# A change to a kernel

A Trainium2 kernel in Tile. Each change is traced through the code before it is run; then its result is given, and at the end why.

## The inputs

From the reference program:

~~~python
D_MODEL = 1024
BATCH = 1
SEQ = 1024
DEPTH = 1
DEC_BATCH = 1
DEC_SEQ = 256
PAST_LEN = 128
GRID_W = 64
N_HEADS = 8
HEAD_DIM = 64
ATTN_WIDTH = N_HEADS * HEAD_DIM
CONV_WIDTH = D_MODEL - ATTN_WIDTH
WIN_H_MAX = 8
WIN_W = 16
Q_COL_BLOCK = 16
K_COL_BLOCK = Q_COL_BLOCK + WIN_W
D_FF = 2816
PROJ_WIDTH = 3 * ATTN_WIDTH + 3 * CONV_WIDTH + 2 * D_MODEL
DEEPNORM_ALPHA = (2 * DEPTH) ** 0.25
DEEPNORM_BETA = (8 * DEPTH) ** -0.25
LN_EPS = 1e-5
kernel_name = 'hybrid_natten_shortconv_deepnorm_encoder'
_first_inputs = setup_inputs
_narrow_inputs = setup_inputs
~~~

The reference program's inputs, by name, type and shape:

~~~text
x_prompt: float32 [1, 1024, 1024]
x_sample: float32 [1, 256, 1024]
w_in: float32 [1, 1024, 5120]
b_in: float32 [1, 5120]
attn_rpb: float32 [1, 8, 15, 31]
sc_conv_w: float32 [1, 3, 512]
sc_conv_b: float32 [1, 512]
w_br_attn: float32 [1, 512, 1024]
w_br_conv: float32 [1, 512, 1024]
w_o: float32 [1, 1024, 1024]
b_o: float32 [1, 1024]
ln1_g: float32 [1, 1024]
ln1_b: float32 [1, 1024]
ffn_w_up: float32 [1, 1024, 5632]
ffn_b_up: float32 [1, 5632]
ffn_conv_w: float32 [1, 3, 5632]
ffn_conv_b: float32 [1, 5632]
ffn_w_down: float32 [1, 2816, 1024]
ffn_b_down: float32 [1, 1024]
ln2_g: float32 [1, 1024]
ln2_b: float32 [1, 1024]
~~~

## The kernel

This version passes the check below. Parts that the changes do not touch are left out, as marked.

~~~python
import math
from contextlib import ExitStack
import concourse.bass as bass
import concourse.tile as tile
from concourse import mybir
from concourse._compat import with_exitstack
from concourse.masks import make_identity
F32 = mybir.dt.float32
F32R = mybir.dt.float32r
BF16 = mybir.dt.bfloat16
AF = mybir.ActivationFunctionType
ALU = mybir.AluOpType
PSUM = bass.MemoryType.PSUM
DRAM = bass.MemoryType.DRAM
P = 128
D = 1024
NK = D // P
SEQS = (1024, 256)
T = sum(SEQS)
TP = SEQS[0]
NT = T // P
FFT = 22
NP = 4
ALPHA = 2.0 ** 0.25
EPS = 1e-5
QSCALE = 64 ** -0.5
BIG = 3.0e38
LAG_T, LAG_V = 5, 7
CHUNKS = ((0, 512), (512, 512), (1024, 256))
PARTS = (slice(0, TP), slice(TP, T))
V_BIN, V_BUP, V_CW, V_CB, V_SW, V_SB, V_G1, V_B1 = 0, 40, 84, 216, 260, 272, 276, 284
NV = 292
@with_exitstack
def encoder_kernel(ctx: ExitStack, tc: tile.TileContext, a: dict, y_prompt, y_sample):
    nc = tc.nc
    def pool(name, side="left", bufs=1, space=None):
        kw = {} if space is None else {"space": space}
        if space is None:
            kw["side"] = side
        return tc.alloc_tile_pool(name=name, bufs=bufs, reuse_waits="tile", **kw)
    ET = mybir.EngineType
    HALF, HT = T // 2, NT // 2
    const = pool("const")
    dram = ctx.enter_context(tc.tile_pool(name="dram", bufs=1, space=DRAM))
    def passes(out, ops, first=True, last=True):
        n = len(ops)
        for i, (l, r) in enumerate(ops):
            nc.tensor.matmul(out, lhsT=l, rhs=r, start=(first and i == 0), stop=(last and i == n - 1))
    def block_view(t, cs):
        if cs.start < TP:
            return t[:, :TP].rearrange("p (r c q) -> p c r q", r=16, c=8)[:, cs.start // P:cs.stop // P]
        return t[:, TP:T].rearrange("p (r c q) -> p c r q", r=4, c=8)
    def blocked(ap, cs):
        return ap.rearrange("p (c r q) -> p c r q", q=8, r=16 if cs.start < TP else 4)
    def diff(dst, p, q):
        nc.vector.tensor_tensor(dst, p, q, ALU.subtract)
    def split2(hi, lo, src):
        nc.scalar.copy(hi, src)
        diff(lo, src, hi.bitcast(F32))
    def split3(x, k, src):
        split2(*(o[:, k, :].rearrange("p (t c) -> p t c", c=P) for o in x), src)
    ORDER = (1, 2, 6, 7, 4, 5, 3)
    class Sevens:
        def __init__(self, seq, st, xops, uw, src, raw_tile, sum_tile, c_tile):
            self.seq, self.st, self.xops, self.uw, self.src = seq, st, xops, uw, src
            self.raw_tile, self.sum_tile, self.c_tile = raw_tile, sum_tile, c_tile
            self.pos = {ip: n for n, ip in enumerate(seq)}
            self.pairs = 1 + max(i for i, _ in seq)
            self.raws, self.sums, self.wops, self.slots, self.c, self.later = {}, {}, {}, {}, ({}, {}), {}
            self.done = set()
        def at_slot(self, n, f):
            self.later.setdefault(n, []).append(f)
        def run_slot(self, n):
            todo = self.later.get(n, [])
            while todo:
                todo.pop(0)()
        def load(self, i, g):
            if i < self.pairs:
                self.raws[i, g] = self.raw_tile(i, g)
                nc.sync.dma_start(out=self.raws[i, g], in_=self.src(i, g))
        def blocks(self, i):
            return [self.raws[i, g][:, c * 512:(c + 1) * 512] for g in range(2) for c in range(2)]
        def sums_a(self, i):
            if i < self.pairs:
                a11, a12, a21, a22 = self.blocks(i)
                self.sums[i] = self.sum_tile(i)
                nc.gpsimd.tensor_tensor(self.sums[i], a21, a22, ALU.add)
                nc.gpsimd.tensor_tensor(a21, a11, a21, ALU.subtract)
        def weights(self, n):
# ... lines 90 to 93 left out
            a11, a12, a21, a22 = self.blocks(i)
            src = {1: a11, 2: a12, 6: a11, 7: a21, 4: a22, 5: self.sums.get(i), 3: a22}[p]
            wh, wl = self.wops[n] = [self.uw.tile([P, 512], F32R, tag=tag, name=tag, bufs=3) for tag in ("uh", "ul")]
            split2(wh, wl, src)
            if p == 1:
                if i not in self.sums:
                    self.sums_a(i)
                nc.gpsimd.tensor_tensor(a11, self.sums[i], a11, ALU.subtract)
            if p == 4:
                nc.gpsimd.tensor_tensor(a22, a12, a11, ALU.subtract)
# ... lines 104 to 106 left out
        def product(self, n):
            ps = self.st[n % 4 // 2].tile([P, 2, 512], F32, tag="st", name="ps_x7")
            (wh, wl), (xh, xl) = self.wops.pop(n), self.xops[self.seq[n][1]]
            for h in range(2):
                xs = slice(h * 320, (h + 1) * 320)
                passes(ps[:, h, :320], [(l[:, k * P:(k + 1) * P], r[:, k, xs])
                                        for k in range(4) for l, r in ((wh, xh), (wh, xl), (wl, xh))])
            self.slots[n] = ps[:, :, :320]
        def evict(self, n):
            i, p = self.seq[n]
            ps = self.slots.pop(n)
            if p in (1, 7):
                self.c[p == 7][i] = self.c_tile(i, int(p == 7))
            e1, o1, e2, o2 = (c[i][:, h * HALF:(h + 1) * HALF].rearrange("p (b c) -> p b c", b=2) if i in c else None
                              for c in self.c for h in range(2))
            if p == 1:
                nc.scalar.copy(o1, ps)
            for d, q in {1: (), 2: ((e1, o1),), 6: ((o1, o1),), 7: ((o2, o1),), 4: ((e2, o2),), 5: ((o2, o2), (o1, o1)),
                         3: ((o1, o1),)}[p]:
                nc.vector.tensor_tensor(d, ps, q, ALU.add)
# ... lines 127 to 135 left out
    warm = vp.tile([P, 512], BF16, name="warm")
    nc.vector.memset(warm, 0.0)
    wps = pa.tile([P, 512], F32, tag="pa", name="ps_w")
    for n in range(8):
        nc.tensor.matmul(wps, lhsT=warm[:, :P], rhs=warm, start=True, stop=True)
    def pair_of(p, pl):
        return [p.tile([P, 4, HALF], F32R, name=f"x{part}{pl}") for part in "hl"]
# ... lines 143 to 145 left out
    for tag in ("uh", "ul"):
        uw.tile([P, 512], F32R, tag=tag, name=tag, bufs=3)
    def up_tile(tag, dt=F32):
        return up.tile([P, T], dt, tag=tag, name=tag, bufs={"c0": 2, "c1": 1, "o": 3, "wr": 2}[tag])
# ... lines 150 to 152 left out
    def xblock(k, h):
        return xr[k][:, h * HALF:(h + 1) * HALF].rearrange("p (t c) -> p t c", c=P)
    def load_x(k):
        raw = vp.tile([P, 512], F32, tag="raw", name="wvraw", bufs=2)
        wv[k] = [vp.tile([P, 512], F32R, name=f"wv{part}{k}") for part in "hl"]
        cuts = {0: (0, 256, HALF, T), 4: (0, HALF, T)}.get(k, (0, T))
        for c0, c1 in zip(cuts, cuts[1:]):
            nc.sync.dma_start(out=xr[k][:, c0:c1], in_=a["xT"][k * P:(k + 1) * P, c0:c1])
            if c0 == 0:
                nc.sync.dma_start(out=raw, in_=a["w_v"][k * P:(k + 1) * P, :])
            for b0, b1 in ((c0, c1),) if c1 - c0 < T else ((0, HALF), (HALF, T)):
                h = b0 // HALF
                hi, lo = (o[:, k % 4, b0 - h * HALF:b1 - h * HALF] for o in xops[plain[k // 4, h]])
                split2(hi, lo, xr[k][:, b0:b1])
                if b0 == 0:
                    split2(*wv[k], raw)
    def differ(k):
        b11, b12, b21, b22 = (xblock(k + r, h) for r in (0, 4) for h in range(2))
        diff(b12, b12, b11)
        diff(b22, b22, b12)
        diff(b11, b22, b11)
        diff(b21, b21, b22)
        split3(xops[6], k, b22)
    def v_mm(ps, t, k):
        (xh, xl), c = xops[plain[k // 4, t // HT]], slice(t % HT * P, (t % HT + 1) * P)
        passes(ps, [(xh[:, k % 4, c], wv[k][0]), (xl[:, k % 4, c], wv[k][0]), (xh[:, k % 4, c], wv[k][1])],
               first=(k == 0), last=(k == NK - 1))
    NPAIR = 18
    TILES = ([(j, 4 + j) for j in range(NP)] + [(12, 20), (13, 21), (16, 17), (14, 22), (15, 23), (18, 19)] +
# ... lines 182 to 184 left out
    pr7 = Sevens(seq, st, xops, uw, lambda i, g: a["w_in"][TILES[i][g]],
                 lambda i, g: uw.tile([P, 1024], F32, tag=f"ur{g}", name="ur", bufs=2),
                 lambda i: uw.tile([P, 512], F32, tag="us", name="us"),
                 lambda i, g: up_tile(f"c{g}"))
    v_dram = dram.tile([NT, P, 512], F32, name="v_dram")
    ps = {t: pa.tile([P, 512], F32, tag="pa", name="ps_v") for t in range(8)}
    KPAIRS = (0, 4, 1, 5, 2, 6, 3, 7)
    for n, k in enumerate(KPAIRS):
        load_x(k)
        for t in range(8):
# ... lines 195 to 200 left out
    vec = const.tile([P, NV], F32, name="vec")
    nc.sync.dma_start(out=vec, in_=a["vecs"])
    ident = const.tile([P, P], F32, name="ident")
    make_identity(nc, ident)
    def v(i):
        return vec[:, i:i + 1]
    qb = const.tile([P, NP], F32, name="qb")
# ... lines 208 to 211 left out
    t44 = const.tile([P, 2 * FFT], F32, name="t44")
    nw2 = const.tile([P, 2 * FFT], F32, name="nw2")
# ... lines 214 to 223 left out
    def wd_tile():
        return wdp.tile([P, 2, 512], F32, tag="wd", name="wd", bufs=2)
    vts = {}
    def v_out(t):
        vts[t // 2] = vts.get(t // 2) or wd_tile()
        vt = vts[t // 2][:, t % 2]
        nc.scalar.copy(vt, ps[t])
        nc.sync.dma_start(out=v_dram[t], in_=vt)
    for t in range(8):
        v_out(t)
    pr7.weights(2)
    for t in range(8, NT):
        ps[t] = pa.tile([P, 512], F32, tag="pa", name="ps_v")
# ... lines 237 to 246 left out
    qk_dram = dram.tile([2 * NP, 3, 2, 64, T], F32, name="qk_dram")
    yc_dram = dram.tile([NP, P, T], F32, name="yc_dram")
    sg_dram = dram.tile([2, NK, P, T], F32, name="sg_dram")
    cvs = {}
    def shift_add(c, src, w0, w2, seqs=(0, 1)):
        for j in seqs:
            s, n = j * TP, SEQS[j]
            nc.vector.scalar_tensor_tensor(c[:, s + 1:s + n], src[:, s:s + n - 1], w0, c[:, s + 1:s + n], ALU.mult, ALU.add)
            nc.vector.scalar_tensor_tensor(c[:, s:s + n - 1], src[:, s + 1:s + n], w2, c[:, s:s + n - 1], ALU.mult, ALU.add)
    def bias(f):
        return v(V_BIN + f)
    def post_qk(j, e):
        def begin(g):
            c = pr7.c[g][j]
            if g == 0:
                nc.vector.tensor_scalar(c, c, -QSCALE, qb[:, j:j + 1], ALU.mult, ALU.add)
            else:
                nc.vector.tensor_scalar(c, c, bias(4 + j), None, ALU.add)
            hi = up_tile("o", F32R)
            nc.scalar.copy(hi, c)
            keep(hi, ((0, 0),) if g == 0 else ((1, 0), (1, 1)))
            pr7.at_slot(e + 2 - g, lambda: low(g, c, hi))
        def low(g, c, hi):
            lo = up_tile("o", F32R)
            diff(lo, c, hi.bitcast(F32))
            keep(lo, ((0, 1),) if g == 0 else ((2, 0), (2, 1)))
        def keep(x, places):
            for m, half in places:
                for hh in range(2):
                    nc.sync.dma_start(out=qk_dram[2 * j + hh, m, half], in_=x[hh * 64:hh * 64 + 64, :].bitcast(F32))
# ... lines 277 to 280 left out
        def product(part):
            u, gc = pr7.c[0][i], pr7.c[1][i]
            if part == 0:
                nc.scalar.activation(u, u, AF.Identity, bias=bias(12 + ct))
                nc.scalar.activation(gc, gc, AF.Identity, bias=bias(20 + ct))
                cu.append(up_tile("o"))
            cs = PARTS[part]
            nc.vector.tensor_tensor(block_view(cu[0], cs), blocked(gc[:, cs], cs), blocked(u[:, cs], cs), ALU.mult)
        def middle():
            cvs[ct] = up_tile("o")
            nc.scalar.activation(cvs[ct], cu[0], AF.Identity, bias=v(V_SB + ct), scale=v(V_SW + 4 + ct))
        def taps(j):
            shift_add(cvs[ct], cu[0], v(V_SW + ct), v(V_SW + 8 + ct), (j,))
        for n, f in ((0, lambda: product(0)), (1, lambda: product(1)), (1, middle), (2, lambda: taps(0)), (3, lambda: taps(1))):
            pr7.at_slot(e + n, f)
    def post_conv_out(i, ct, e):
        def begin(g):
            c = pr7.c[g][i]
            nc.scalar.activation(c, c, AF.Identity, bias=bias(16 + ct + g))
            for cs in PARTS:
                nc.vector.tensor_tensor(blocked(c[:, cs], cs), blocked(c[:, cs], cs), block_view(cvs[ct + g], cs), ALU.mult)
            nc.sync.dma_start(out=yc_dram[ct + g], in_=c)
        pr7.at_slot(e - 1, lambda: begin(1))
        pr7.at_slot(e + 1, lambda: begin(0))
    def post_gates(i, e):
        def gate(g):
            c, f = pr7.c[g][i], TILES[i][g]
            nc.scalar.activation(c, c, AF.Sigmoid, bias=bias(f))
            nc.sync.dma_start(out=sg_dram[(f - 24) // NK, (f - 24) % NK], in_=c)
        pr7.at_slot(e - 1, lambda: gate(1))
        pr7.at_slot(e, lambda: gate(0))
    NS = len(seq)
    for i, (f, _) in enumerate(TILES):
        e = pr7.pos[i, 3] + 1
        if f < NP:
# ... lines 316 to 324 left out
    for p, n in ((7, 0), (4, 1), (5, 2)):
        for k in range(4):
            src = {7: xblock(k, 0), 4: xblock(k + 4, 0), 5: xblock(k, 1)}[p]
            pr7.at_slot(n, lambda p=p, k=k, src=src: split3(xops[p], k, src))
    ycf, staged, head, vals = [], {}, {}, {}
    def yc_load(j):
        ycf.append(up_tile("o" if j < 3 else "wr"))
        nc.sync.dma_start(out=ycf[j], in_=yc_dram[j])
    def yc_split(j, cs):
        split2(yc[0][:, j, cs], yc[1][:, j, cs], ycf[j][:, cs])
    def head_load(h):
        if h >= 2 * NP:
            return
        staged[h, "m"] = tb.tile([P, 3, P], F32, tag="mm", name="mm", bufs=1)
        nc.sync.dma_start(out=staged[h, "m"], in_=a["tab_p"][h].rearrange("r q d k -> (r q) d k"))
        staged[h, "s"] = tb.tile([P, 2, 256], F32, tag="ms", name="ms", bufs=1)
        nc.sync.dma_start(out=staged[h, "s"], in_=a["tab_s"][h])
    def head_tiles(h):
        if h < 2 * NP:
            head[h] = [kqp.tile([P, T], F32R, tag=n, name=n, bufs=2) for n in ("q2", "k2", "kl")]
            for m in (1, 0, 2):
                nc.gpsimd.dma_start(out=head[h][m], in_=qk_dram[h, m].rearrange("a p t -> (a p) t"))
    def head_tables(h, step):
# ... lines 348 to 350 left out
        if step < 2:
            lo, m0 = ((P, 384), (0, 640))[step]
            t = tb.tile([P, 256], F32, tag="te", name="te", bufs=4)
            nc.gpsimd.tensor_tensor(t, mk[:, m0:m0 + 256], mf[:, lo:lo + 256], ALU.subtract)
        elif step == 2:
            t = tb.tile([P, 384], F32, tag="ti", name="ti", bufs=2)
            nc.gpsimd.tensor_tensor(t, mk[:, 0:384], mf, ALU.subtract)
        else:
            t = tb.tile([P, 2, 256], F32, tag="ts", name="ts", bufs=2)
# ... lines 360 to 364 left out
    def v_load(j):
        if j < NP:
            staged["v", j] = at.tile([P, NT, P], F32, tag="vf", name="vf", bufs=2)
            nc.sync.dma_start(out=staged["v", j], in_=v_dram[:, :, j * P:(j + 1) * P].rearrange("t p c -> p t c"))
    def v_split(j, part):
        if j < NP:
            if part == 0:
                vals[j] = [staged["v", j]] + [at.tile([P, NT, P], F32R, tag=tag, name=tag, bufs=2) for tag in ("vh", "vl")]
            vf, vh, vl = vals[j]
            ts = (slice(0, 5), slice(5, NT))[part]
            split2(vh[:, ts], vl[:, ts], vf[:, ts])
    PER, NU = 3 * 3 * NP, 20
    raws, wbr, mc = {}, {}, []
    def w_load(d):
        if d < 2 * NK:
            raws[d] = wsm.tile([P, 512], F32, tag="wraw", name="wraw", bufs=2)
            nc.sync.dma_start(out=raws[d], in_=a["w_brc" if d < NK else "w_bra"][d % NK])
        if d < NK:
            mc.append(ring.tile([P, T], F32, tag="m", name="mc"))
            nc.sync.dma_start(out=mc[d], in_=sg_dram[1, d])
    def w_split(d):
        if d:
            wbr[d] = [wsm.tile([P, 512], F32R, tag=tag, name=tag, bufs=2) for tag in ("wh", "wl")]
        split2(*wbr[d], raws[d])
    NH = FFT // 2
    wd_dram = dram.tile([8, NH, P, 2, 512], F32, name="wd_dram")
    w5_dram = dram.tile([NH, P, 512], F32, name="w5_dram")
    quarters = {}
    def wd_load(i):
        rows = [up_tile("o" if i > 3 and i % 2 == 0 else "wr") for r in range(2)]
        for r, t in enumerate(rows):
            nc.sync.dma_start(out=t[:, :D], in_=a["w_down"][(i + r * NH) * P:(i + r * NH + 1) * P, :])
        quarters[i] = [t[:, c * 512:(c + 1) * 512] for t in rows for c in range(2)]
    def wd_step(i, step):
        b11, b12, b21, b22 = quarters[i]
        p, src, minuend, less = ((5, b11, b12, b11), (2, b21, None, None), (3, b22, None, None), (7, b12, b22, b12),
                                 (6, b11, b22, b11), (4, b11, b21, b11))[step]
        if minuend is not None:
            diff(src, minuend, less)
        if p == 5:
            nc.sync.dma_start(out=w5_dram[i], in_=src)
        else:
            wd = wd_tile()
            split2(wd[:, 0].bitcast(F32R), wd[:, 1].bitcast(F32R), src)
            nc.sync.dma_start(out=wd_dram[p, i], in_=wd)
    for i in range(NH):
        first, gap = (14 * (i + 1) + 4, 2) if i < 4 else (73 + (i - 4) * 13 // 2, 1)
        pr7.at_slot(first - 3, lambda i=i: wd_load(i))
# ... lines 413 to 417 left out
    for n in range(NS + 3):
# ... lines 419 to 426 left out
        if n == NS - 3:
# ... lines 428 to 436 left out
            def halves_tile(name):
                return [p.tile([P, NP, T], F32R, tag="g", name=name) for p in (gp_a, gp_b)]
            yc = halves_tile("yc")
            mk = tb.tile([P, 896], BF16, name="mk")
            mks = tb.tile([P, 2, 256], BF16, name="mks")
# ... lines 442 to 445 left out
            wbr[0] = [wsm.tile([P, 512], F32R, tag=tag, name=tag, bufs=2) for tag in ("wh", "wl")]
# ... lines 447 to 472 left out
    at.tile([P, T], F32, tag="yaf", name="yaf", bufs=NP)
    v_load(0)
    at.tile([P, 1920], F32, name="spare")
    zeros = at.tile([P, 512], BF16, name="zeros")
    nc.vector.memset(zeros, 0.0)
    pending = []
    def emptied():
        while pending:
            pending.pop(0)()
    def stream():
        for d in range(NK):
# ... lines 484 to 486 left out
            for c0, cn in CHUNKS:
                cs = slice(c0, c0 + cn)
                ps = ch.tile([P, 512], F32, tag="ch", name="ps_ch")
                ops = [op for k in range(NP) for op in branch_ops(wbr[d], yc, k, cs)]
                for i, (l, r) in enumerate(ops):
                    nc.tensor.matmul(ps[:, :cn], lhsT=l, rhs=r, start=(i == 0), stop=(i == len(ops) - 1))
                    if i < len(ops) - 1:
# ... lines 494 to 499 left out
    def branch_ops(w, x, k, cs):
        (wh, wl), ks = w, slice(k * P, (k + 1) * P)
        return [(wh[:, ks], x[0][:, k, cs]), (wh[:, ks], x[1][:, k, cs]), (wl[:, ks], x[0][:, k, cs])]
    filler, filled = stream(), [0]
    def fill(n):
        for _ in range(n):
            next(filler, None)
            filled[0] += 1
    probs, turned, yas, banks = {}, {}, {}, {}
    def scores(n):
# ... lines 510 to 513 left out
        s_ps = ps_s.tile([P, 384], F32, tag="s", name="s_ps")
        cq, ck = slice(c * P, (c + 1) * P), slice(b0 * P, b1 * P)
        passes(s_ps[:, :nk], [(q2[:, cq], k2[:, ck]), (q2[:, cq], kl[:, ck])])
        st = at.tile([P, 4], F32, tag="stat", name="stat", bufs=12)
        sp = at.tile([P, 384], F32, tag="sp", name="sp", bufs=LAG_T + 3)
# ... lines 519 to 521 left out
    def exponents(n):
        sp, b0, st, nk = probs[n]
        nc.scalar.activation(sp[:, :nk], sp[:, :nk], AF.Exp, bias=st[:, 0:1], scale=-1.0, accum_out=st[:, 1:2])
    def normalise(n):
        sp, b0, st, nk = probs[n]
        nc.vector.reciprocal(st[:, 2:3], st[:, 1:2])
        nc.gpsimd.tensor_tensor(sp[:, :nk], sp[:, :nk], st[:, 2:3].to_broadcast([P, nk]), ALU.mult)
    def reached(m):
        b = m % 10
        return range(max(b - 1, 0), min(b + 2, 8)) if b < 8 else range(8, 10)
    def turn(m):
        b, qs = m % 10, reached(m)
        lone = {3: 2, 4: 0}.get(b)
        t_ps = ps_t.tile([P, 384], F32, tag="t", name="t_ps")
        for i, c in enumerate(qs):
            sp, b0 = probs[m - b + c][:2]
            nc.tensor.transpose(t_ps[:, i * P:(i + 1) * P], sp[:, (b - b0) * P:(b - b0 + 1) * P], ident)
        i0, i1 = (0, len(qs)) if lone is None else (0, 2) if lone else (1, 3)
        cs = slice(i0 * P, i1 * P)
        ph = at.tile([P, 384], F32R, tag="ph", name="ph", bufs=3)
        pl = at.tile([P, 384], F32R, tag="pl", name="pl", bufs=3)
        nc.scalar.copy(ph[:, cs], t_ps[:, cs])
        nc.vector.tensor_tensor(pl[:, cs], t_ps[:, cs], ph[:, cs].bitcast(F32), ALU.subtract)
        pt = None
        if lone is not None:
            pt = at.tile([P, P], F32, tag="pt", name="pt", bufs=1)
            nc.vector.tensor_copy(pt, t_ps[:, lone * P:(lone + 1) * P])
        turned[m] = ph, pl, pt, lone, i0, i1
    def outputs(m):
# ... lines 551 to 554 left out
        def place(i, n):
            c = qs[i]
            return banks[c // 4][:, c % 4 * P:(c % 4 + n) * P]
        if b in (0, 3, 8):
            bank = ps_o.tile([P, 512], F32, tag="o", name="o_ps")
# ... lines 560 to 566 left out
        if b == 0 and hh == 0:
            yas[j] = at.tile([P, T], F32, tag="yaf", name="yaf", bufs=NP)
        hs = slice(hh * 64, hh * 64 + 64)
        done = {4: (0, 0, 512), 7: (1, 512, TP), 9: (2, TP, T)}.get(b)
        if done:
            g, c0, c1 = done
            nc.scalar.activation(yas[j][hs, c0:c1], banks[g][hs, :c1 - c0], AF.Identity, bias=vec[hs, V_BIN + 8 + j:V_BIN + 9 + j])
    units, total, FIRST, RAMP = NP * NU, NK * PER, 14, 5
    ya = None
    def ya_split(j, cs):
        split2(ya[0][:, j, cs], ya[1][:, j, cs], yas[j][:, cs])
    def upkeep(n):
        h, u = divmod(n + 10, 10)
# ... lines 580 to 591 left out
    for n in range(units + LAG_V):
# ... lines 593 to 618 left out
        elif ya is not None and pieces:
            pieces.pop(0)()
    for c0, cn in CHUNKS:
        ya_split(NP - 1, slice(c0, c0 + cn))
# ... lines 623 to 631 left out
    def x_tile(name):
        return xqa.tile([P, 4, HALF], F32R, tag="x", name=name, bufs=8)
# ... lines 634 to 637 left out
    def gates_in(d):
        if d < NK:
            merged[d] = [tmp.tile([P, T], F32, tag="ga", name="ga"), None]
            nc.sync.dma_start(out=merged[d][0], in_=sg_dram[0, d])
    def wo_load(n):
        half, kk = divmod(n, 4)
        src = a["w_o"][kk * 256:(kk + 1) * 256, half * 512:(half + 1) * 512].rearrange("(k p) c -> p k c", p=P)
        woraws[n] = wpool.tile([P, 2, 512], F32, tag="wraw", name="woraw", bufs=2)
        nc.sync.dma_start(out=woraws[n], in_=src)
    def wo_split(n, eng):
        half, kk = divmod(n, 4)
        if half == 0:
            wh, wl = (ring.tile([P, 2, 512], F32R, tag="m", name=n) for n in ("woh", "wol"))
        elif kk == 0:
            wh, wl = (wpool.tile([P, 2, 512], F32R, tag="wl", name=n, bufs=2) for n in ("woh", "wol"))
        else:
            wh, wl = (wx.tile([P, 2, 512], F32R, name=f"{n}{kk}") for n in ("woh", "wol"))
        nc.scalar.copy(wh, woraws[n])
        eng.tensor_tensor(wl, woraws[n], wh.bitcast(F32), ALU.subtract)
        wo[half].append((wh, wl))
    def bra(d, cs, ps, ks, first, last):
        passes(ps, [op for k in ks for op in branch_ops(wbr[NK + d], ya, k, cs)], first=first, last=last)
    def merge(d, cs, ps):
        ga, mf = merged[d]
        nc.vector.tensor_tensor(ga[:, cs], ps, ga[:, cs], ALU.mult)
        eng = nc.vector if d == NK - 1 else nc.gpsimd
        eng.tensor_tensor(block_view(mf, cs), blocked(ga[:, cs], cs), blocked(mc[d][:, cs], cs), ALU.add)
    def merge_end(d):
        mf = merged[d][1]
        for c0, c1 in ((0, HALF), (HALF, TP), (TP, T)):
            h, o = c0 // HALF, c0 // HALF * HALF
            split2(*(x[:, d % 4, c0 - o:c1 - o] for x in mx[h][d // 4]), mf[:, c0:c1])
    def bank():
        return cc.tile([P, 512], F32, tag="cc", name="ps_ch")
# ... lines 672 to 683 left out
    for d in range(NK):
        merged[d][1] = tmp.tile([P, T], F32, tag="mf", name="mf")
        for i, cs in enumerate(chunks):
            ps = early.get((d, cs.start))
            if ps is None:
# ... lines 689 to 710 left out
    yh = [p.tile([P, HT, D], F32, tag="g", name=n) for p, n in ((gp_a, "ya1"), (gp_b, "yb1"))]
    t7 = pool("t7", "right")
    wx = pool("wx", "right")
    bo = t7.tile([P, D], F32, name="bo")
    nc.scalar.dma_start(out=bo, in_=a["b_o"].to_broadcast([P, D]))
    x1_dram = dram.tile([NT, P, D], F32, name="x1_dram")
    h_dram = dram.tile([FFT, P, T], F32, name="h_dram")
    stats = [const.tile([P, 2, 6], F32, name=f"st{t}") for t in range(NT)]
    def yrow(t):
        return yh[t // HT][:, t % HT, :]
    def x_rows(t, cs):
        src, t0 = (a["x_prompt"], t) if t < 8 else (a["x_sample"], t - 8)
        return src[t0 * P:(t0 + 1) * P, cs]
    def lns_tile():
        return const.tile([P, 8], F32, tag="lns", name="lns", bufs=3)
    def ln_var(t, s):
        nc.vector.bn_aggr(s[:, 0:2], stats[t])
        nc.vector.tensor_scalar(s[:, 2:3], s[:, 1:2], EPS, None, ALU.add)
        nc.scalar.activation(s[:, 3:4], s[:, 2:3], AF.Sqrt)
    def ln_end(t, s, dst):
        mu, ve, r, e = s[:, 0:1], s[:, 2:3], s[:, 3:4], s[:, 4:5]
        nc.vector.reciprocal(r, r)
        nc.vector.tensor_scalar(e, r, r, ve, ALU.mult, ALU.mult)
        nc.vector.tensor_scalar(e, e, -0.5, 1.5, ALU.mult, ALU.add)
        nc.vector.tensor_tensor(r, r, e, ALU.mult)
        nc.vector.scalar_tensor_tensor(e, mu, -1.0, r, ALU.mult, ALU.mult)
        nc.scalar.activation(dst, yrow(t), AF.Identity, bias=e, scale=r)
        nc.scalar.dma_start(out=x1_dram[t], in_=dst)
    KORDER = (0, 4, 1, 5, 2, 6, 3, 7)
    def x1_step(k, t0, t1, rows=None):
        cn = (t1 - t0) * P
        pz = sm.tile([P, 512], F32, tag="sm", name="pz")
        for i, t in enumerate(range(t0, t1)):
            src = yrow(t) if rows is None else rows
            nc.tensor.transpose(pz[:, i * P:(i + 1) * P], src[:, k * P:(k + 1) * P], ident)
        nc.scalar.activation(yh[t0 // HT][:, t0 % HT:t0 % HT + t1 - t0, k * P:(k + 1) * P],
                             pz[:, :cn].rearrange("p (t c) -> p t c", c=P), AF.Identity, bias=v(V_B1 + k), scale=v(V_G1 + k))
    def wo_mm(ps, w, t, k):
        (wh, wl), (mh, ml) = w[k // 2], mx[t // HT][k // 4]
        c = slice(t % HT * P, (t % HT + 1) * P)
        passes(ps, [(mh[:, k % 4, c], wh[:, k % 2, :]), (ml[:, k % 4, c], wh[:, k % 2, :]), (mh[:, k % 4, c], wl[:, k % 2, :])],
               first=(k == 0), last=(k == NK - 1))
    xops = {}
    def xsplit(p, k, src):
        split3(xops[p], k, src)
    B = {(r, c): [yh[c][:, :, (4 * r + k) * P:(4 * r + k + 1) * P] for k in range(4)] for r in range(2) for c in range(2)}
    after = {2: (0, 3), 4: (3, 5), 7: (5, 8), 8: (8, 9)}
# ... lines 758 to 760 left out
    early = [sm.tile([P, 512], F32, tag="sm", name="ps_o") for t in range(2)]
# ... lines 762 to 765 left out
    for t, half in [(0, 0), (1, 0), (0, 1), (1, 1)] + [(t, half) for t in range(2, NT) for half in range(2)]:
        cs = slice(half * 512, (half + 1) * 512)
        xb = t7.tile([P, 512], F32, tag="xb", name="xb", bufs=2)
# ... lines 769 to 772 left out
        else:
            ps = big.tile([P, 512], F32, tag="big", name="ps_o")
            for k in range(NK):
                wo_mm(ps, wo[half], t, k)
                if fill:
                    fill.pop(0)()
        if t == 9 and half == 0:
            for k in range(4):
                diff(B[0, 1][k][:, 0:3, :], B[0, 1][k][:, 0:3, :], B[0, 0][k][:, 0:3, :])
        if t == NT - 1 and half == 1:
            break
# ... lines 784 to 804 left out
    first_raws = xqb.tile([P, 4 * HALF], F32, tag="x5h", name="ur")
    xops[5] = [None, xqb.tile([P, 4, HALF], F32R, name="xl5")]
    xops[4] = [xqb.tile([P, 4, HALF], F32R, name=f"x{part}4") for part in "hl"]
    t2 = xqb.tile([P, 4, HALF], F32, tag="x3h", name="t2")
    spare = xqb.tile([P, 4 * HALF], F32, tag="x3l", name="spare")
# ... lines 810 to 812 left out
    def raw_tile(i, g):
        return (first_raws[:, i * 1024:(i + 1) * 1024] if i < 2 and g == 0 else
                uw.tile([P, 1024], F32, tag=f"ur{g}", name="ur", bufs=2))
    def sum_tile(i):
        return spare[:, D + i * 512:D + (i + 1) * 512] if i < 2 else uw.tile([P, 512], F32, tag="us", name="us")
    def c_tile(i, g):
        if g == 0 and i == FFT - 1:
            return last_c
        return (uw, up)[g].tile([P, T], F32, tag="c", name="c", bufs=2)
# ... lines 822 to 826 left out
    def conv(i, g):
        f, c = i + g * FFT, (c1, c2)[g].pop(i)
        w0, w2 = cw[0][:, f:f + 1], cw[2][:, f:f + 1]
        o = obuf[:, (2 * i + g) % 4, :] if i < FFT - 2 else up.tile([P, T], F32, tag="o", name="o", bufs=2)
        nc.scalar.activation(o, c, AF.Identity, bias=beff[:, f:f + 1], scale=cw[1][:, f:f + 1])
        def taps(s, n):
            nc.vector.scalar_tensor_tensor(o[:, s + 1:s + n], c[:, s:s + n - 1], w0, o[:, s + 1:s + n], ALU.mult, ALU.add)
            nc.vector.scalar_tensor_tensor(o[:, s:s + n - 1], c[:, s + 1:s + n], w2, o[:, s:s + n - 1], ALU.mult, ALU.add)
        def ends():
            taps(TP, T - TP)
            e0, e2 = o[:, 0:T:TP], o[:, TP - 1:T:T - TP]
            nc.vector.tensor_scalar(e0, e0, nw0[:, f:f + 1], None, ALU.add)
            nc.vector.tensor_scalar(e2, e2, nw2[:, f:f + 1], None, ALU.add)
        return o, lambda: taps(0, TP), ends
    def gated(i, o, u):
        nc.scalar.activation(o, o, AF.Gelu_apprx_tanh)
        nc.gpsimd.tensor_tensor(o, o, u, ALU.mult)
        nc.sync.dma_start(out=h_dram[i], in_=o)
    def value_conv(i, e):
        u, body, ends = conv(i, 1)
        at_slot(e, body)
        at_slot(e, lambda: gate_conv(i, e, u))
        at_slot(e + 1, ends)
    def gate_conv(i, e, u):
        o, body, ends = conv(i, 0)
        at_slot(e + 1, body)
        at_slot(e + 2, ends)
        at_slot(e + 2, lambda: gated(i, o, u))
    def first_conv():
        (o, body, ends), (u, u_body, u_ends) = conv(0, 0), conv(0, 1)
        for n, f in ((13, body), (14, ends), (14, u_body), (15, u_ends), (15, lambda: gated(0, o, u))):
            at_slot(n, f)
    at_slot(13, first_conv)
    at_slot(16, lambda: value_conv(1, 16))
    for i in range(2, FFT):
        at_slot(pos[i, 3], lambda i=i: value_conv(i, pos[i, 3] + 1))
        at_slot(pos[i, 1] - 4, lambda i=i: sums_a(i))
    def t2_of(k):
        return t2[:, k, :].rearrange("p (t c) -> p t c", c=P)
    def differ(p, k):
        if p == 6:
            diff(B[0, 1][k][:, 3:5, :], B[0, 1][k][:, 3:5, :], B[0, 0][k][:, 3:5, :])
            diff(t2_of(k), B[1, 1][k], B[0, 1][k])
        elif p == 7:
            diff(B[0, 0][k], t2_of(k), B[0, 0][k])
        elif p == 4:
            diff(B[1, 0][k], B[1, 0][k], t2_of(k))
    def form(p, part):
        src = {6: t2_of, 7: lambda k: B[0, 0][k], 4: lambda k: B[1, 0][k], 5: lambda k: B[0, 1][k], 3: lambda k: B[1, 1][k]}[p]
        if part == 0 and p == 5:
            xops[5][0] = xqb.tile([P, 4, HALF], F32R, tag="x5h", name="xh5")
        if part == 0 and p == 3:
            xops[3] = [xqb.tile([P, 4, HALF], F32R, tag=f"x3{c}", name=f"x{c}3") for c in "hl"]
        for f, k in (((differ, 0), (differ, 1), (xsplit, 0), (differ, 2), (xsplit, 1)), ((differ, 3), (xsplit, 2), (xsplit, 3)))[part]:
            f(p, k, *([src(k)] if f is xsplit else []))
    for j, p in enumerate((6, 7, 4, 5, 3)):
        for part in range(2):
            at_slot(2 * j + 1 + part, lambda p=p, part=part: form(p, part))
    DORDER = (1, 7, 5, 6, 4, 2, 3)
    ND, WLOOK = 7 * NH, 6
    a11, hraws, wraws, hs, ws, ahead = {}, {}, {}, {}, {}, [0, 0]
    def ring_tile(tag):
        shape, dt, bufs = {"hr": ([P, HALF], F32, 8), "wd": ([P, 2, 512], F32R, 7), "fd": ([P, 2, HALF], F32R, 7)}[tag]
        return dwa.tile(shape, dt, tag=tag, name=tag, bufs=bufs)
    def kept(k):
        a11[k] = a11.get(k) if k in a11 else dwa.tile([P, HALF], F32, name=f"a11_{k}")
        return a11[k]
    def dn_load(q):
        p, k = DORDER[q // NH], q % NH
        if p in (1, 5):
            wraws[q] = ring_tile("hr")[:, :512]
            nc.sync.dma_start(out=wraws[q], in_=a["w_down"][k * P:(k + 1) * P, :512] if p == 1 else w5_dram[k])
        part = {1: (0, 0), 7: (0, 1), 5: (1, 1), 4: (1, 1), 2: (1, 0)}.get(p)
        if part:
            hraws[q] = kept(k) if p == 1 else dsum[:, k, :] if p == 7 else ring_tile("hr")
            nc.sync.dma_start(out=hraws[q], in_=h_dram[k + part[0] * NH][:, part[1] * HALF:(part[1] + 1) * HALF])
    def dn_loads(q):
        while ahead[0] < ND and ahead[0] <= q + (3 if DORDER[ahead[0] // NH] == 5 else 5):
            dn_load(ahead[0])
            ahead[0] += 1
    def dn_weights(q):
        if q < ND and DORDER[q // NH] not in (1, 5):
            ws[q] = ring_tile("wd")
            nc.gpsimd.dma_start(out=ws[q], in_=wd_dram[DORDER[q // NH], q % NH])
    def dn_prep(q):
        p, k = DORDER[q // NH], q % NH
        raw, s = hraws.pop(q, None), dsum[:, k, :]
        if p == 7:
            raw = ring_tile("hr")
            diff(raw, a11[k], s)
        if p == 5:
            nc.vector.tensor_tensor(s, s, raw, ALU.add)
        if p == 6:
            diff(s, s, a11[k])
        if p in (1, 5):
            ws[q] = ring_tile("wd")
            split2(ws[q][:, 0], ws[q][:, 1], wraws.pop(q))
        hs[q] = ring_tile("fd")
        split2(hs[q][:, 0], hs[q][:, 1], s if p in (5, 6, 3) else raw)
        if p == 2:
            diff(s, raw, s)
        dn_loads(q)
    def dn_next():
        if ahead[1] < ND:
            dn_prep(ahead[1])
            ahead[1] += 1
    for g in range(2):
        for i in range(2):
            up_load(i, g)
    up_weights(0)
    nc.vector.tensor_tensor(yrow(t)[:, cs], ps, yrow(t)[:, cs], ALU.add)
    nc.vector.bn_stats(stats[t][:, half, :], yrow(t)[:, cs])
    s = lns_tile()
    ln_var(NT - 1, s)
    up_weights(1)
    ln_end(NT - 1, s, row9)
    up_weights(2)
    for n in range(NS + 3):
        if n < NS - 2:
            product(n)
        up_weights(n + 2 + (n == 0))
        if n == 1:
            for k in KORDER:
                x1_step(k, NT - 1, NT, row9)
            big.release()
            sm.release()
            st.append(pool("st1", bufs=2, space=PSUM))
        if n == 13:
            obuf = gp_b.tile([P, 4, T], F32, tag="g", name="o4")
        if n == pos[FFT - 1, 1]:
            dnraw = gp_b.tile([P, HT, D], F32, tag="g", name="dnraw")
            last_c = dnraw[:, 3:5, :].rearrange("p a b -> p (a b)")[:, :T]
        if n <= 6:
            run_slot(n)
        if n == 6:
            gp_a.release()
            up = pool("up", "right")
        if 0 < n <= NS:
            evict(n - 1)
        if n == NS - 3:
            product(n + 1)
            product(n + 2)
            uw.release()
            xqb.release()
            xqa.release()
            dwa = pool("dwa")
            first = ring_tile("hr")
            for k in range(3):
                kept(k)
            for tag in ("wd", "fd"):
                ring_tile(tag)
            for k in range(3, NH):
                kept(k)
            dsum = dwa.tile([P, NH, HALF], F32, name="dsum")
            dn_loads(0)
        if NS - 3 < n <= NS:
            dn_next()
        if n == NS:
            dn_next()
        run_slot(n)
        if n > NS:
            dn_next()
    up.release()
    for p in reversed(st):
        p.release()
    dp = pool("dp", bufs=8, space=PSUM)
    dy = pool("dy", "right")
    gr, br = dnraw[:, 3, :], dnraw[:, 4, :]
    g2, b2 = gr, br
    ys = [dy.tile([P, D], F32, name=f"y{t}") for t in range(NT)]
    ss = [dy.tile([P, 8], F32, name=f"ss{t}") for t in range(NT)]
    zs, rest = {}, {}
    L, R = slice(0, 512), slice(512, D)
    def z_tile(name):
        return dy.tile([P, D], F32, tag="z", name=name, bufs=5)
    def row_load(dst, n):
        nc.scalar.dma_start(out=dst, in_=a[n].to_broadcast([P, D]))
    def residual(dst, c):
        nc.vector.tensor_tensor(dst, dst, gr[:, c], ALU.mult)
        nc.vector.tensor_tensor(dst, dst, br[:, c], ALU.add)
    def add(dst, p, q):
        nc.vector.tensor_tensor(dst, p, q, ALU.add)
    def add_sum(t, half, q):
        cs = (L, R)[half]
        if t < HT - 1 or t >= HT:
            nc.vector.tensor_tensor_reduce(out=ys[t][:, cs], in0=ys[t][:, cs], in1=q, scale=1.0, scalar=0.0,
                                           op0=ALU.add, op1=ALU.add, accum_out=ss[t][:, 6 + half:7 + half])
        else:
            add(ys[t][:, cs], ys[t][:, cs], q)
            nc.vector.bn_stats(stats[t][:, half, :], ys[t][:, cs])
    def dn_mm(ps, q, t, first, last):
        (fh, fl), wt, ts_ = (hs[q][:, 0], hs[q][:, 1]), ws[q], slice(t * P, (t + 1) * P)
        passes(ps, [(fh[:, ts_], wt[:, 0]), (fl[:, ts_], wt[:, 0]), (fh[:, ts_], wt[:, 1])], first=first, last=last)
    def dn_evict(p, t, ps):
        (c11, c12), (c21, c22) = ((ys[u][:, L], ys[u][:, R]) for u in (t, t + HT))
        if p in (1, 7, 5):
            nc.scalar.copy({1: c12, 7: c21, 5: c22}[p], ps)
        if p == 1:
            add(c11, c11, ps)
        if p == 6:
            add(c12, c12, ps)
        if p == 4:
            add_sum(t + HT, 0, ps)
        if p in (2, 3):
            add_sum(t, int(p == 3), ps)
    beside = {}
    def at_step(n, f):
        beside.setdefault(n, []).append(f)
    def rows_in():
        bd = z_tile("bd")
        for dst, name in ((gr, "ln1_g"), (br, "ln1_b"), (bd, "b_down")):
            row_load(dst, name)
        rest["bd"] = bd
    def rows_scaled():
        nc.vector.tensor_scalar(gr, gr, ALPHA, None, ALU.mult)
        nc.vector.scalar_tensor_tensor(br, br, ALPHA, rest["bd"], ALU.mult, ALU.add)
    def left_in(t):
        nc.sync.dma_start(out=ys[t][:, L], in_=x1_dram[t][:, L])
    def right_in(t):
        rest[t] = dnraw[:, 0:3, :].rearrange("p a b -> p (a b)")[:, t * 512:(t + 1) * 512]
        nc.sync.dma_start(out=rest[t], in_=x1_dram[t][:, R])
    def row_in(t):
        rest[t] = z_tile("yr")
        nc.sync.dma_start(out=rest[t], in_=x1_dram[t])
    def sums(t, part):
        (c11, c12), (c21, c22) = ((ys[u][:, L], ys[u][:, R]) for u in (t, t + HT))
        if part == 0:
            add(c21, c21, c12)
            add(c12, c12, c22)
        elif part == 1:
            add(c22, c22, c21)
            add(c21, c21, rest[t + HT][:, L])
            add_sum(t + HT, 1, rest[t + HT][:, R])
        else:
            add(c12, c12, rest[t])
    def second_norm(t, part):
        if part == 0:
            zs[t] = z_tile("z")
            mean(t)
        else:
            var(ss[t])
            for _ in rstd(ss[t]):
                pass
            finish(t, slice(0, CUT))
            finish_pool(t, slice(CUT, D))
            store(t, slice(0, D))
    at_step(0, rows_in)
    at_step(4, rows_scaled)
    at_step(40, lambda: (row_load(g2, "ln2_g"), row_load(b2, "ln2_b")))
    for t in range(HT):
        u = t + HT
        for n, f in ((2 + t, lambda t=t: left_in(t)), (6 + t, lambda t=t: residual(ys[t][:, L], L)),
                     (12 + 2 * t, lambda u=u: row_in(u)), (16 + 2 * t, lambda u=u: residual(rest[u], slice(0, D))),
                     (26 + 2 * t, lambda t=t: right_in(t)), (30 + 2 * t, lambda t=t: residual(rest[t], R)),
                     (44 + 2 * t, lambda t=t: sums(t, 0)), (45 + 2 * t, lambda t=t: sums(t, 1)),
                     (55 + 2 * t, lambda t=t: sums(t, 2)),
                     (56 + 3 * t, lambda u=u: second_norm(u, 0)), (58 + 3 * t, lambda u=u: second_norm(u, 1))):
            at_step(n, f)
    def centre(t, c, eng):
        if eng is nc.vector:
            eng.scalar_tensor_tensor(zs[t][:, c], ys[t][:, c], ss[t][:, 0:1], g2[:, c], ALU.subtract, ALU.mult)
        else:
            nc.scalar.activation(zs[t][:, c], ys[t][:, c], AF.Identity, bias=ss[t][:, 5:6])
            eng.tensor_tensor(zs[t][:, c], zs[t][:, c], g2[:, c], ALU.mult)
    def finish(t, c):
        nc.vector.scalar_tensor_tensor(zs[t][:, c], zs[t][:, c], ss[t][:, 3:4], b2[:, c], ALU.mult, ALU.add)
    def finish_pool(t, c):
        nc.scalar.activation(zs[t][:, c], zs[t][:, c], AF.Identity, scale=ss[t][:, 3:4])
        nc.gpsimd.tensor_tensor(zs[t][:, c], zs[t][:, c], b2[:, c], ALU.add)
    def store(t, c):
        dst, t0 = (y_prompt, t) if t < 8 else (y_sample, t - 8)
        nc.sync.dma_start(out=dst[t0 * P:(t0 + 1) * P, c], in_=zs[t][:, c])
    def mean(t):
        s = ss[t]
        nc.vector.tensor_scalar(s[:, 0:1], s[:, 6:7], s[:, 7:8], 1.0 / D, ALU.add, ALU.mult)
        nc.vector.tensor_scalar(s[:, 5:6], s[:, 0:1], -1.0, None, ALU.mult)
        nc.scalar.activation(zs[t], ys[t], AF.Square, bias=s[:, 5:6], accum_out=s[:, 1:2])
        centre(t, slice(0, D), nc.gpsimd)
    def var(s):
        nc.vector.tensor_scalar(s[:, 2:3], s[:, 1:2], 1.0 / D, EPS, ALU.mult, ALU.add)
        nc.scalar.activation(s[:, 3:4], s[:, 2:3], AF.Sqrt)
    def rstd(s):
        ve, r, e = s[:, 2:3], s[:, 3:4], s[:, 4:5]
        yield nc.vector.reciprocal(r, r)
        yield nc.vector.tensor_scalar(e, r, r, ve, ALU.mult, ALU.mult)
        yield nc.vector.tensor_scalar(e, e, -0.5, 1.5, ALU.mult, ALU.add)
        yield nc.vector.tensor_tensor(r, r, e, ALU.mult)
    CUT = 768
    def token(t, ps):
        end = t == HT - 1
        zs[t] = z_tile("z")
        if t > 0:
            var(ss[t - 1])
        if t > 1:
            finish(t - 2, slice(0, CUT))
            store(t - 2, slice(0, D))
        chain = rstd(ss[t - 1]) if t > 0 else iter(())
        if end:
            for _ in chain:
                pass
        dn_evict(3, t, ps)
        next(chain, None)
        if not end:
            mean(t)
        for _ in chain:
            pass
        if 0 < t < HT - 1:
            finish_pool(t - 1, slice(CUT, D))
    DEEP = 6
    banks = [dp.tile([P, 512], F32, tag="dn", name="ps_dn") for m in range(8)]
    for n, p in enumerate(DORDER):
        ps = [banks[(5 * n + t + 4) % 8] for t in range(HT)]
        tail = DEEP if p == 3 else 0
        for k in range(NH - tail):
            q = n * NH + k
            for t in range(HT):
                dn_mm(ps[t], q, t, k == 0, k == NH - 1)
            dn_next()
            dn_weights(q + WLOOK)
            for f in beside.get(q, ()):
                f()
        for t in range(HT):
            if tail:
                for k in range(NH - tail, NH):
                    dn_mm(ps[t], n * NH + k, t, False, k == NH - 1)
                token(t, ps[t])
            else:
                dn_evict(p, t, ps[t])
    s = ss[t]
    nc.vector.bn_aggr(s[:, 0:2], stats[t])
    nc.vector.tensor_scalar(s[:, 5:6], s[:, 0:1], -1.0, None, ALU.mult)
    nc.vector.tensor_scalar(s[:, 2:3], s[:, 1:2], EPS, None, ALU.add)
    finish_pool(t - 1, slice(512, D))
    store(t - 1, slice(512, D))
    nc.scalar.activation(s[:, 3:4], s[:, 2:3], AF.Sqrt)
    centre(t, slice(640, D), nc.gpsimd)
    centre(t, slice(0, 640), nc.vector)
    chain = rstd(s)
    next(chain)
    next(chain)
    finish(t - 1, slice(0, 512))
    store(t - 1, slice(0, 512))
    for _ in chain:
        pass
    finish_pool(t, slice(640, D))
    finish(t, slice(0, 640))
    store(t, slice(0, 640))
    store(t, slice(640, D))
    every.__exit__(None, None, None)
    for p in (dy, gp_b, dwa, const, dp):
        p.release()
def _masks():
    import numpy as np
    import ml_dtypes
    def col_ok(q, k):
        s = np.clip(q - 8, 0, 48)
        return (k >= s) & (k < s + 16)
    def win(c, b0, b1):
        q = 8 * c + np.arange(8)
        k = 8 * np.arange(b0, b1)[:, None] + np.arange(8)
        return col_ok(q[:, None, None], k)
    rs = np.clip(np.arange(16) - 4, 0, 8)
    row = (np.arange(16) >= rs[:, None]) & (np.arange(16) < rs[:, None] + 8)
    parts = []
    for c, b0, b1 in ((1, 0, 3), (0, 0, 2), (7, 6, 8)):
        ok = row[:, None, None, :, None] & win(c, b0, b1)[None, :, :, None, :]
        parts.append(np.where(ok, 0.0, BIG).reshape(P, -1))
    ms = np.full((4, 4, 8, 2, 8, 4, 8), BIG)
    for f in range(2):
        for cb in range(4):
            c = 4 * f + cb
            b0, b1 = max(c - 1, 0), min(c + 2, 8)
            ok = win(c, b0, b1)
            ms[cb, :, :, f, b0:b1] = np.where(ok, 0.0, BIG)[None, :, :, None, :]
    return (np.concatenate(parts, axis=1).astype(ml_dtypes.bfloat16),
            ms.reshape(P, 2, 256).astype(ml_dtypes.bfloat16))
def kernel(**inputs):
    import numpy as np
    import concourse.bacc as bacc
    from concourse.bass_utils import run_bass_kernel_spmd
    i = {k: np.asarray(x) for k, x in inputs.items()}
    x_p, x_s = i["x_prompt"][0], i["x_sample"][0]
    def cols(x):
        return x.reshape(-1, P).T
    vecs = np.concatenate([
        cols(i["b_in"][0]), cols(i["ffn_b_up"][0]),
        *(cols(i["ffn_conv_w"][0, t]) for t in range(3)), cols(i["ffn_conv_b"][0]),
        *(cols(i["sc_conv_w"][0, t]) for t in range(3)), cols(i["sc_conv_b"][0]),
        cols(i["ln1_g"][0]), cols(i["ln1_b"][0])], axis=1)
    def blocks(x):
        return x.reshape(-1, 8, 8, D).transpose(1, 0, 2, 3).reshape(-1, D)
    def wtiles(w, nk):
        return w.reshape(nk, P, -1, P).transpose(2, 1, 0, 3).reshape(-1, P, nk * P)
    flat = np.pad(i["attn_rpb"][0], ((0, 0), (8, 8), (0, 0))).reshape(8, -1)
    rows, e = np.arange(16), np.arange(8)
    tab = flat[:, 7 + 31 * np.arange(31)[:, None, None, None] - e[:, None, None] + e[:, None] + 8 * np.arange(3)]
    mask_p, mask_s = _masks()
    short = tab[:, 15 - rows[:4, None] + rows[:4]].transpose(0, 1, 3, 5, 2, 4).reshape(8, 32, 3, 32)
# ... lines 1225 to 1247 left out
    aps = {k: nc.dram_tensor(f"in_{k}", x.shape, mybir.dt.from_np(x.dtype), kind="ExternalInput").ap()
           for k, x in arrays.items()}
    outs = [nc.dram_tensor(f"out_{n}", (s, D), F32, kind="ExternalOutput").ap() for n, s in enumerate(SEQS)]
# ... lines 1251 to 1255 left out
~~~

## The check

Each version is built for the chip and then run in the instruction-level simulator with its race detector on. The run must end, and the outputs must be finite and agree with the reference within bounds. A version can fail by a data race, a semaphore race, a deadlock, NaN or inf, wrong values, a read of memory that it has not written, or a refusal by the build. The simulator fills memory that was never written with NaN and refuses most reads of bytes that still belong to an earlier tile. Tile gives a tile its slot at its first write; tiles of one tag take their slots in the order in which the code first writes them, while other ready work may be reordered; a deadlock over slots is found when the kernel is built. The race detector takes semaphore waits and drains, with what follows from them, as order. Queue order serves between TensorE's matmuls and transposes, except in the row-tile case below; on another engine it does not order a compute instruction's write after an earlier compute instruction's read, whatever the distance. It also counts as data races, when nothing orders them, two engines on one PSUM bank and 32-partition quadrant, reads included; two matmuls from different row tiles of one tiling mode into one bank and quadrant; and two Pool instructions in which different Q7 cores both read or both write the same 16 partitions, the cores being counted from each operand's start partition. A wait on an engine's compute instruction covers its earlier compute instructions. Most reads of SBUF or PSUM bytes last written under another tensor's name are refused, padding included.

## Change 1, to the kernel above

~~~diff
--- before.py
+++ after.py
@@ -908,7 +908,7 @@
         if q < ND and DORDER[q // NH] not in (1, 5):
             ws[q] = ring_tile("wd")
             nc.gpsimd.dma_start(out=ws[q], in_=wd_dram[DORDER[q // NH], q % NH])
-    def dn_prep(q):
+    def dn_high(q):
         p, k = DORDER[q // NH], q % NH
         raw, s = hraws.pop(q, None), dsum[:, k, :]
         if p == 7:
@@ -918,18 +918,27 @@
             nc.vector.tensor_tensor(s, s, raw, ALU.add)
         if p == 6:
             diff(s, s, a11[k])
+        src = s if p in (5, 6, 3) else raw
         if p in (1, 5):
             ws[q] = ring_tile("wd")
-            split2(ws[q][:, 0], ws[q][:, 1], wraws.pop(q))
+            nc.scalar.copy(ws[q][:, 0], wraws[q])
         hs[q] = ring_tile("fd")
-        split2(hs[q][:, 0], hs[q][:, 1], s if p in (5, 6, 3) else raw)
+        nc.scalar.copy(hs[q][:, 0], src)
+        low[q] = src
+        dn_loads(q)
+    def dn_low(q):
+        p, src = DORDER[q // NH], low.pop(q)
+        if p in (1, 5):
+            diff(ws[q][:, 1], wraws.pop(q), ws[q][:, 0].bitcast(F32))
+        diff(hs[q][:, 1], src, hs[q][:, 0].bitcast(F32))
         if p == 2:
-            diff(s, raw, s)
-        dn_loads(q)
+            diff(dsum[:, q % NH, :], src, dsum[:, q % NH, :])
+    low = {}
     def dn_next():
-        if ahead[1] < ND:
-            dn_prep(ahead[1])
-            ahead[1] += 1
+        for n, f in enumerate((dn_high, dn_low)):
+            if 0 <= ahead[1] - n < ND:
+                f(ahead[1] - n)
+        ahead[1] += 1
     for g in range(2):
         for i in range(2):
             up_load(i, g)
@@ -1079,8 +1088,9 @@
                      (12 + 2 * t, lambda u=u: row_in(u)), (16 + 2 * t, lambda u=u: residual(rest[u], slice(0, D))),
                      (26 + 2 * t, lambda t=t: right_in(t)), (30 + 2 * t, lambda t=t: residual(rest[t], R)),
                      (44 + 2 * t, lambda t=t: sums(t, 0)), (45 + 2 * t, lambda t=t: sums(t, 1)),
-                     (55 + 2 * t, lambda t=t: sums(t, 2)),
-                     (56 + 3 * t, lambda u=u: second_norm(u, 0)), (58 + 3 * t, lambda u=u: second_norm(u, 1))):
+                     (56 + 2 * t, lambda t=t: sums(t, 2)),
+                     ((55, 58, 61, 66, 69)[t], lambda u=u: second_norm(u, 0)),
+                     ((57, 60, 63, 68, 70)[t], lambda u=u: second_norm(u, 1))):
             at_step(n, f)
     def centre(t, c, eng):
         if eng is nc.vector:
~~~

### Trace

1. Diff, hunk by hunk.
- `dn_prep` becomes `dn_high(q)`: the sums in `dsum`, the `ring_tile` calls ("hr", "wd", "fd"), the scalar copies into plane 0 of `ws[q]` and `hs[q]`, `low[q] = src`, `dn_loads(q)`.
- New `dn_low(q)`: the subtractions into plane 1 of `ws[q]` (p 1, 5) and `hs[q]` (all p), and the `dsum` update for p 2.
- `dn_next` runs `dn_high(ahead[1])`, then `dn_low(ahead[1] - 1)`, each guarded by `0 <= ... < ND`, and always increments.
- Schedule: `sums(t, 2)` moves to steps 56, 58, ..., 64; `second_norm` part 0 to 55, 58, 61, 66, 69 and part 1 to 57, 60, 63, 68, 70. Touched: "z" slots, `ss`, `ys`.

2. Constants. `NH = FFT // 2` = 11 and `ND` = 7 * 11 = 77, so q runs 0..76. `DORDER = (1, 7, 5, 6, 4, 2, 3)` gives p 1 for q 0..10, 7 for 11..21, 5 for 22..32, 6 for 33..43, 4 for 44..54, 2 for 55..65 and 3 for 66..76.

3. First calls. In `for n in range(NS + 3)`, `if NS - 3 < n <= NS: dn_next()` fires at NS-2, NS-1 and NS: three calls. `if n == NS: dn_next()` adds one. `if n > NS: dn_next()` adds two at NS+1 and NS+2. Six calls precede the down loop, with `ahead[1]` = 0..5: highs 0..5 and lows 0..4. The first call's `dn_low(-1)` is excluded by `0 <=`.

4. Is the low plane ready for the first matmuls? Step q = 0 uses `hs[0][:, 1]` and `ws[0]`, written by `dn_low(0)` in the second call. After the matmuls of step q the call has index q + 6: high(q+6), low(q+5). Step q needs low(q), made in call q+1, so from 0 through 70 it is ahead in program order, and Tile supplies the semaphore from the tile access. Closed for the main loop.

5. Slots of "fd" and "wd", 7 each. `dn_high(q+6)` after step q takes the slot of tile q-1, whose matmuls and low write are already issued. The moved low writes lengthen no lifetime beyond those matmuls. `dn_weights(q + WLOOK)` for the other phases is unchanged. Closed.

6. Slots of "hr", 8. The low subtraction now reads `wraws` or `raw` one call later, while `dn_loads(q)` still runs inside `dn_high(q)`. In the middle of phase 5, loads reach q+3 with two tiles per trip: pairs q-1..q+3 make 10 tiles. The load of `wraws[q+3]` takes the slot of `wraws[q-2]`, last read in `dn_low(q-2)`, which is issued in the call before.
Is it a cycle? That subtraction needs `wraws[q-2]`, `ws[q-2][:, 0]` and the already placed `ws[q-2]`; none depends on the later load. The subtraction runs on VectorE, not behind the blocked DMA on SP, so it clears. At the phase border, `wraws[25]` takes the slot of raw20 (sequence w22 r22 raw20 w23 r23 raw21 w24 r24) and waits on low(20), in call 21. Call 21 uses loads already placed, so no dependence returns to that load. This is a delay and not a cycle.

7. `dsum` hazards. For p 5, 6 and 3, `src` is `dsum[:, k, :]`, read by low(q) after high(q+1), which alters plane k+1 only. At borders, high(33) writes plane 0 while low(32) reads plane 10. For p 2, `diff(dsum[:, q % NH, :], src, ...)` uses the same k and the same operand as the old line; p 3 reads that plane 11 calls later, and for q = 65 low(65) precedes high(76). For p 7, `src` is the ring tile written by `diff(raw, a11[k], s)`, so it is kept across the call. Values survive.

8. Operands. `ws[q][:, 0].bitcast(F32)` and `hs[q][:, 0].bitcast(F32)` are what `split2` formed with `hi.bitcast(F32)`; engines and memories are the same. The name `low` is also a nested function of `post_qk`, but local there. Legal.

9. Last trips. The down loop runs `for k in range(NH - tail)`, with `tail = DEEP if p == 3 else 0` and `DEEP = 6`. Six phases give 66 calls of `dn_next`, and the last gives 5 (q 66..70): 71. With the six of step 3 that is 77 calls, `ahead[1]` = 0..76. The old code needed exactly 77 preps and got them.
The new code needs a 78th call, with index 77, for `dn_low(76)`. Call 76, after the matmuls of q = 70, runs `dn_high(76)` and `dn_low(75)`. After that run `dn_weights(76)`, the `beside` entry of step 70 and the tail `for k in range(NH - tail, NH)` with `dn_mm` and then `token`; none of them calls `dn_next` or `dn_low`. No left-out block lies between the definition of `dn_next` and the end of the down loop.

10. Does anything read the missing plane? In the tail, k = 10 gives q = 76, and `dn_mm` takes `fl = hs[q][:, 1]` in `(fl[:, ts_], wt[:, 0])`, for each of the five t. `hs[76]` is an "fd" tile whose only write is `nc.scalar.copy(hs[q][:, 0], src)`. Its slot is seven tiles back, that of `hs[69]`, whose plane 1 bytes remain under the earlier tile's name. `ws[76]` is complete, since for p 3 it comes from `wd_dram` by DMA. So the stationary operand of the second of the three products is unwritten in this tile. Tile orders accesses but fills nothing.

11. Schedule hunk. `second_norm(u, 0)` for t = 0 at 55 needs `add_sum(t + HT, 0, ps)` of p 4, issued after step 54; satisfied. `sums(4, 1)` runs at 53. "z" has 5 slots: bd, five `yr`, then z; the first z takes the slot of the second `yr`, last read at step 47. Steps 69 and 70 both exist, 70 being the last `beside` step executed. `sums(t, 2)` ends at 64, before `add_sum(t, 1)` of p 3. Nothing fails here.

12. Weighing. The "hr" pressure and the moved norms close. The pipeline drain does not: 77 calls give 77 highs but only 76 lows, on every schedule. The forecast is that the build accepts the kernel and the run is stopped at the first tail matmul with q = 76, which reads `hs[76][:, 1]` while those bytes still belong to the earlier "fd" tile.

Verdict before the run: it reads memory that it has not written, or goes out of bounds (chance of passing: 3 in 100).

### Result

The version read memory that it had not written, or went out of bounds.

~~~text
RuntimeError: Attempt to read data for sbuf tensor fd_16163 (id: 1787) accessed memory that's potentially conflicting with
  - fd_15984 (line 890, id: 1771)
~~~

## Trying a fix

Steps 9 and 10 found this: 77 calls of `dn_next` issue no `dn_low(76)`. `fd_16163` (id 1787) fits `hs[76]`, its plane 1 unwritten; `fd_15984` (line 890, id 1771) is the slot's earlier tile. The 78th call must precede the tail matmuls.

~~~diff
--- before.py
+++ after.py
@@ -1156,4 +1156,6 @@
             for f in beside.get(q, ()):
                 f()
+        if tail:
+            dn_next()
         for t in range(HT):
             if tail:
~~~

The added call runs once, with `ahead[1]` = 77. The bound excludes `dn_high(77)`, and `dn_low(76)` writes the missing plane before any tail matmul. It allocates no tile and starts no load, so no ring changes. The remaining risk is a fault hidden behind the first one in the moved norms or in the tail; the "z" slots, `ss` and `ys` orders counted in step 11 speak against it. Chance of passing: 92 in 100.

The patched version passed the check.

The run confirms that the missing low part was the fault, and no other shows; it was not run on a chip. This is a cure, and it gives up nothing of the change. In the cause, "must precede the tail matmuls" is too strict: `hs[76]` is first used at k = 10, so a call between k = 9 and k = 10 of t = 0 would do. The moved norms were not run alone.

## Why change 1 failed

The check's rule decides the case: most reads of bytes last written under another tensor's name are refused, and so was this one. Before the change `dn_prep(q)` wrote both planes of `hs[q]` through `split2` in one call, so 77 calls were enough.

A chip would be harmed too, by the code: nothing writes the plane, so the product uses whatever the slot holds as the low part. The size of the error was not run.

The trace in hindsight. The forecast of step 12 was right, and steps 9 and 10 decided it.

Step 7's "p 3 reads that plane 11 calls later" holds only for the read in `dn_low(q+11)`: `dn_low(q)` runs in call q+1 and `dn_high(q+11)` in call q+11, so the first read is 10 calls later.

Step 11 is false in "the first z takes the slot of the second `yr`, last read at step 47": with five slots the seventh "z" tile takes that of the second one written, the first `yr`, last read by `sums(0, 1)` at step 45.

Step 12 is loose in "the first tail matmul with q = 76, which reads `hs[76][:, 1]`": by the code the first of the three products reads plane 0, and the second reads plane 1, as step 10 says.

None of these affects the finding. The patched version builds and runs, which settles the "hr" cycle doubt of step 6.

To carry over. When a per-item step is split into two halves run one call apart, count the calls up to the last consumer: N items need N + 1 calls, or a separate call of the second half for the last item, before its consumer, and a loop shortened by a tail may supply only N.
